# A change to a kernel

A Trainium2 kernel in Tile. Each change is traced through the code before it is run; then its result is given, and at the end why.

## The inputs

From the reference program:

~~~python
D_MODEL = 1024
BATCH = 1
SEQ = 512
DEPTH = 2
MEM_LEN = 256
D_FF = 2816
CONV_CH = 256
CONV_W = 31
SC_CH = 256
SC_W = 3
N_HEADS = 8
HEAD_DIM = 64
ATT_W = N_HEADS * HEAD_DIM
IDX_HEADS = 4
IDX_DIM = 64
TOPK_MAX = 256
Q_BLOCK = 128
ROPE_THETA = 10000.0
XA_HEADS = 4
XA_DIM = D_MODEL // XA_HEADS
MIX_W = CONV_CH + SC_CH + ATT_W
SPLIT_SIZES = (CONV_CH, CONV_CH,
               SC_CH, SC_CH, SC_CH,
               ATT_W, ATT_W, ATT_W,
               IDX_HEADS * IDX_DIM, IDX_DIM, IDX_HEADS)
N_IN = sum(SPLIT_SIZES)
SPLIT_POINTS = tuple(int(v) for v in np.cumsum(SPLIT_SIZES)[:-1])
IDX_SCALE = (IDX_HEADS ** -0.5) * (IDX_DIM ** -0.5)
RET_HEADS = 4
RET_QK_DIM = 64
RET_V_DIM = 128
RET_CHUNK = 128
DIFF_HEADS = 4
DIFF_HEAD_DIM = 64
DIFF_V_DIM = 2 * DIFF_HEAD_DIM
FFN_HIDDEN = ((int(math.ceil(8 * D_MODEL / 3)) + 255) // 256) * 256
NORM_EPS = 1e-6
RET_Q_W = RET_HEADS * RET_QK_DIM
RET_V_W = RET_HEADS * RET_V_DIM
DIFF_V_W = DIFF_HEADS * DIFF_V_DIM
def setup_inputs(seed=0):
    out = dict(first_inputs(seed))
    for name, value in second_inputs(seed + 1).items():
        if name != "x":
            out[name + "_2"] = value
    return out
def setup_inputs(seed=0):
    import zlib
    import numpy as np
    out = dict(_drawn_inputs(seed))
    spreads = {}
    factors = {'ffn1_norm': 3.291,
     'conf_ln_g': 4.903,
     'conf_ln_b': 4.841,
     'xa_norm': 8.0,
     'mem_norm': 8.0,
     'ffn2_norm': 5.337,
     'final_norm': 3.314,
     'ret_norm_2': 17.005,
     'diff_norm_2': 12.894,
     'ffn_norm_2': 2.979,
     'final_norm_2': 8.119}
    for name, (base, spread) in spreads.items():
        noise = np.random.default_rng([zlib.crc32(name.encode()), seed]).standard_normal(out[name].shape)
        drawn = base * np.exp(spread * noise) if base else spread * noise
        out[name] = __import__('jax').numpy.asarray(drawn.astype(out[name].dtype))
    for name, factor in factors.items():
        out[name] = (out[name] * factor).astype(out[name].dtype)
    return out
~~~

## The kernel

This version passes the check below. Parts that the changes do not touch are left out, as marked.

~~~python
import math
import os
from contextlib import ExitStack
import numpy as np
import concourse.bass as bass
from concourse import mybir
F32 = mybir.dt.float32
F32R = mybir.dt.float32r
I32 = mybir.dt.int32
AF = mybir.ActivationFunctionType
ALU = mybir.AluOpType
AX = mybir.AxisListType
P = 128
T = 512
D = 1024
KT = 8
F = 2816
FT = 22
MEM = 256
NB = 4
EPS = 1e-6
LN_EPS = 1e-5
NEG = -1.0e30
TAKEN = -3.0e38
TOPK = 128
PARTS = ((0, 12), (12, 10))
CHUNK = 1024
NA, NC, NRAW, NHL = 18, 26, 3, 3
def cut(K, N, kc, nc_, k_parts=None):
    out = []
    for k0, kn in k_parts or ((0, K // P),):
        for c0 in range(0, N, nc_):
            cn = min(nc_, N - c0)
            for k in range(k0, k0 + kn, kc):
                out.append((k, min(kc, k0 + kn - k), c0, cn))
    return out
def pack(W, pieces):
    return np.concatenate([
        W[k * P:(k + n) * P, c0:c0 + cn].reshape(n, P, cn).transpose(1, 0, 2).reshape(-1)
        for k, n, c0, cn in pieces])
GU_CUT = cut(D, 2 * F, 4, 256)
DN_CUT = cut(F, D, 4, 256, PARTS)
SQ_CUT = cut(D, D, 4, 256)
IDX_CUT = cut(D, 324, 2, 324)
TOK_CUT = cut(D, 512, 2, 512)
CONV_CUT = cut(D, 1280, 4, 256)
MK_CUT = SQ_CUT
MV_CUT = cut(D, D, 2, 512)
# ... lines 49 to 54 stand in the diff
    for k, kn, c0, cn in cuts:
        gs.setdefault(c0, []).append((at, k, kn, cn))
        at += P * kn * cn
    gs = list(gs.items())
    return [gs[:lead]] + [[g] for g in gs[lead:]]
def plan():
    def ffn(gu, dn):
        return [q for i in range(len(PARTS)) for q in ((gu, *GU_PART[i], 1), (dn, *DN_PART[i], 1))]
    out = []
    for l in range(2):
        out += ffn(f"ffn1_gu{l}", f"ffn1_down{l}")
        out += [(f"w_idx{l}", IDX_CUT, 0, 1), (f"w_k{l}", TOK_CUT, 0, 1), (f"w_q{l}", TOK_CUT, 0, 1), (f"w_v{l}", TOK_CUT, 0, 1),
                (f"w_conv{l}", CONV_CUT, 0, 1), (f"xa_wk{l}", MK_CUT, 0, 1), (f"xa_wv{l}", MV_CUT, 0, 1),
                (f"w_out{l}", SQ_CUT, 0, 2), (f"xa_wq{l}", SQ_CUT, 0, 1), (f"xa_wo{l}", SQ_CUT, 0, 2)]
# ... lines 69 to 75 stand in the diff
class Rows:
    def __init__(self, net, s, n, w=T, dt=F32R):
        self.per = 2 * T // w
        self.w = w
        self.tiles = [None] * ((n + self.per - 1) // self.per)
        self.net, self.s, self.dt = net, s, dt
    def slot(self, i):
        if self.tiles[i] is None:
            self.tiles[i] = self.net.C(self.s, [P, self.per, self.w], self.dt)
        return self.tiles[i]
    def __call__(self, j):
        return self.slot(j // self.per)[:, j % self.per]
class Two:
    def __init__(self, net, s, n, w=T):
        self.hi, self.lo = Rows(net, s + "h", n, w), Rows(net, s + "l", n, w)
class Norm:
    def __init__(self, net, g, first=None):
        self.net, self.g, self.first = net, g, first
        self.x = Two(net, "x", KT)
        self.S = self.S1 = None
    def feed(self, js):
        net, nc = self.net, self.net.nc
        for j in js:
            net.split(net.X[:, j], self.x.hi(j), self.x.lo(j), scale=self.g(j))
        for j in js:
            if self.S is None:
                self.S = net.A("S")
                nc.scalar.activation(out=self.S, in_=net.X[:, j], func=AF.Square)
            else:
                q = net.A("sq")
                nc.scalar.activation(out=q, in_=net.X[:, j], func=AF.Square)
                nc.vector.tensor_tensor(out=self.S, in0=self.S, in1=q, op=ALU.add)
            if self.first is not None:
                if self.S1 is None:
                    self.S1 = net.A("S1")
                    nc.scalar.activation(out=self.S1, in_=net.X[:, j], func=AF.Square, scale=self.first(j))
                else:
                    q = net.A("sq")
                    nc.scalar.activation(out=q, in_=net.X[:, j], func=AF.Square, scale=self.first(j))
                    nc.vector.tensor_tensor(out=self.S1, in0=self.S1, in1=q, op=ALU.add)
    def stats(self):
        net, nc = self.net, self.net.nc
        yield 3.0
        self.rcol = net.pool.tile([P, NB], F32, name=net.name("rcol"), tag="rcol", bufs=3)
        pc = net.columns(self.S)
        if self.first is None:
            net.rsqrt(pc, D, NB, self.rcol)
        else:
            pc1 = net.columns(self.S1)
            r1 = net.pool.tile([P, NB], F32, name=net.name("rcol"), tag="rcol", bufs=3)
            net.rsqrt(pc, D, NB, r1)
            v = net.small("v1", NB)
            nc.vector.tensor_tensor(out=v, in0=pc1, in1=r1, op=ALU.mult)
            nc.vector.tensor_tensor(out=v, in0=v, in1=r1, op=ALU.mult)
            net.rsqrt(v, D, NB, self.rcol)
            nc.vector.tensor_tensor(out=self.rcol, in0=self.rcol, in1=r1, op=ALU.mult)
# ... lines 132 to 134 left out
            for j in range(KT):
                x = net.X[:, j]
                nc.vector.scalar_tensor_tensor(out=x, in0=x, scalar=self.first(j), in1=RB1, op0=ALU.mult, op1=ALU.mult)
        yield 2.0
        self.RB = net.pool.tile([P, T], F32, name=net.name("RB"), tag="RB", bufs=1)
        net.spread(self.rcol, self.RB)
    def start(self):
        self.gen = self.net.spawn(self.stats())
    def ready(self):
        self.net.finish(self.gen)
        return self.rcol, self.RB
class Net:
    def __init__(self, ctx, tc, h):
        self.tc, self.nc, self.h = tc, tc.nc, h
        self.pool = ctx.enter_context(tc.tile_pool(name="sb", bufs=1))
        self.psum = ctx.enter_context(tc.tile_pool(name="ps", bufs=8, space=bass.MemoryType.PSUM))
# ... lines 151 to 153 left out
        self.todo = [(name, ps[i][0], ps[i][2], ps[i][3]) for name, cuts, at, lead in plan() for now in turns_of(cuts, at, lead)
                     for i in range(len(now[0][1])) for _, ps in now]
        self.ahead = []
    def name(self, s):
        self.n += 1
        return f"{s}_{self.n}"
    def const(self, shape, s, dt=F32):
        return self.pool.tile(shape, dt, name=s, tag=s, bufs=1)
    def A(self, s="a", shape=(P, T), dt=F32):
        return self.pool.tile(list(shape), dt, name=self.name(s), tag="A", bufs=NA)
    def C(self, s, shape, dt=F32R):
        return self.pool.tile(list(shape), dt, name=self.name(s), tag="C", bufs=NC)
    def small(self, s, n, bufs=24):
        return self.pool.tile([P, n], F32, name=self.name(s), tag="small", bufs=bufs)
    def bank(self, s="ps"):
        return self.psum.tile([P, T], F32, name=self.name(s), tag="ps", bufs=8)
    def spawn(self, gen, at=0.0):
        e = [gen, self.clk + at]
        self.bg.append(e)
        return e
# ... lines 174 to 179 left out
    def resume(self, e):
        try:
            e[1] = max(e[1], self.clk) + next(e[0])
        except StopIteration:
            self.bg = [x for x in self.bg if x is not e]
    def finish(self, e):
        while any(x is e for x in self.bg):
            n = min(self.bg, key=lambda x: x[1])
            self.clk = max(self.clk, n[1])
            self.resume(n)
    def flush(self):
        while self.bg:
            self.finish(self.bg[0])
    def mm(self, out, l, r, start, stop):
        self.nc.tensor.matmul(out, l, r, start=start, stop=stop)
        n = 1
        for d in r.shape[1:]:
            n *= d
        self.clk += max(0.107 if l.shape[-1] > 64 else 0.056, n / 2400.0) + 0.0025
    def mm3(self, out, lh, ll, rh, rl, start, stop):
# ... lines 200 to 205 stand in the diff
    def fetch(self, name, at, kn, cn):
        nc = self.nc
        sz = kn * cn
        raw = self.pool.tile([P, CHUNK], F32, name=self.name("wr"), tag="wraw", bufs=NRAW)
        src = self.h[name][at:at + P * sz].rearrange("(p s) -> p s", p=P)
        nc.sync.dma_start(raw[:, :sz], src)
        hi = self.pool.tile([P, CHUNK], F32R, name=self.name("wh"), tag="whi", bufs=NHL)
        lo = self.pool.tile([P, CHUNK], F32R, name=self.name("wl"), tag="wlo", bufs=NHL)
        nc.scalar.copy(hi[:, :sz], raw[:, :sz])
        eng = nc.gpsimd if name.startswith(LO_NAMES) else nc.vector
        eng.tensor_tensor(out=lo[:, :sz], in0=raw[:, :sz], in1=hi[:, :sz].bitcast(F32), op=ALU.subtract)
        v = "p (k c) -> p k c"
        return hi[:, :sz].rearrange(v, k=kn), lo[:, :sz].rearrange(v, k=kn)
    def look(self, n):
        while len(self.ahead) <= n and self.todo:
            p = self.todo.pop(0)
            self.ahead.append((p[:2], self.fetch(*p)))
    def piece(self, name, at):
        self.look(AHEAD)
        key, parts = self.ahead.pop(0)
        assert key == (name, at), (key, name, at)
        return parts
    def gemm_t(self, name, cuts, x, evac, n=T, at=0, lead=1, gate=None):
        for now in turns_of(cuts, at, lead):
            banks = [[self.bank() for _ in range(ps[0][3] // P)] for _, ps in now]
            for i in range(len(now[0][1])):
                if gate is not None:
                    gate(i)
                for (c0, ps), bk in zip(now, banks):
                    off, k0, kn, cn = ps[i]
                    wh, wl = self.piece(name, off)
                    for kk in range(kn):
                        k = k0 + kk
                        for t, b in enumerate(bk):
                            s = slice(t * P, (t + 1) * P)
                            self.mm3(b[:, :n], wh[:, kk, s], wl[:, kk, s], x.hi(k), x.lo(k),
                                     i == 0 and kk == 0, i == len(ps) - 1 and kk == kn - 1)
                        self.tick()
# ... lines 244 to 251 stand in the diff
                for kk in range(kn):
                    k = k0 + kk
                    for b in range(nblk):
                        s = slice(b * P, (b + 1) * P)
                        self.mm3(banks[b][:, :cn], x.hi(k)[:, s], x.lo(k)[:, s], wh[:, kk], wl[:, kk],
                                 i == 0 and kk == 0, i == len(ps) - 1 and kk == kn - 1)
                    self.tick()
            evac(c0, banks)
    def split(self, src, hi, lo, scale=None):
        nc = self.nc
        if scale is None:
            nc.scalar.copy(hi, src)
            nc.vector.tensor_tensor(out=lo, in0=src, in1=hi.bitcast(F32), op=ALU.subtract)
        else:
            nc.scalar.activation(out=hi, in_=src, func=AF.Copy, scale=scale)
            nc.vector.scalar_tensor_tensor(out=lo, in0=src, scalar=scale, in1=hi.bitcast(F32), op0=ALU.mult, op1=ALU.subtract)
    def rsqrt(self, src, n, w, out):
# ... lines 269 to 271 left out
        nc.scalar.activation(out=s, in_=src, func=AF.Sqrt, scale=1.0 / n, bias=self.eps)
        nc.vector.tensor_scalar(out=v, in0=src, scalar1=1.0 / n, scalar2=EPS, op0=ALU.mult, op1=ALU.add)
# ... lines 274 to 278 left out
        nc.vector.tensor_scalar(out=t, in0=t, scalar1=-0.5, scalar2=1.5, op0=ALU.mult, op1=ALU.add)
        nc.vector.tensor_tensor(out=out, in0=y, in1=t, op=ALU.mult)
    def columns(self, S):
        nb = S.shape[-1] // P
        pc = self.bank("pc")
# ... lines 284 to 287 left out
    def spread(self, rcol, out, nb=NB):
        pr = self.bank("pr")
        for b in range(nb):
            self.turn(pr[:, b * P:(b + 1) * P], rcol[:, b:b + 1].to_broadcast([P, P]))
        self.nc.scalar.copy(out, pr[:, :nb * P])
# ... lines 293 to 295 left out
    def add_x(self, norm, scale=None, last=True):
        def evac(c, banks):
            nc = self.nc
            for i, ps in enumerate(banks):
                x = self.X[:, c + i]
                if scale is None:
                    nc.vector.tensor_tensor(out=x, in0=ps, in1=x, op=ALU.add)
                else:
                    nc.vector.scalar_tensor_tensor(out=x, in0=ps, scalar=scale, in1=x, op0=ALU.mult, op1=ALU.add)
            if last and norm is not None:
                norm.feed([c, c + 1])
                if c == KT - 2:
                    norm.start()
        return evac
    def ffn(self, norm, nxt, wgu, wdn, scale):
        nc = self.nc
        for part, (f0, fn) in enumerate(PARTS):
            H = Two(self, "H", fn)
            def evac(c, banks, f0=f0, H=H):
                _, RB = norm.ready()
                f = c // 2 - f0
                g = self.A("g")
                nc.vector.tensor_tensor(out=g, in0=banks[0], in1=RB, op=ALU.mult)
                nc.scalar.activation(out=g, in_=g, func=AF.Silu)
                u = self.A("u")
                nc.vector.tensor_tensor(out=u, in0=banks[1], in1=RB, op=ALU.mult)
                nc.vector.tensor_tensor(out=u, in0=u, in1=g, op=ALU.mult)
                self.split(u, H.hi(f), H.lo(f))
            cuts, at = GU_PART[part]
            self.gemm_t(wgu, cuts, norm.x, evac, at=at)
            cuts, at = DN_PART[part]
            self.gemm_t(wdn, cuts, H, self.add_x(nxt, None if scale == 1.0 else scale, part == len(PARTS) - 1), at=at)
    def rope_tables(self):
        nc = self.nc
        pos = self.const([P, NB], "pos", I32)
        nc.sync.dma_start(pos, self.h["positions"])
        posf = self.small("posf", NB)
# ... lines 333 to 335 left out
        ang = self.A("ang", [P, NB, 32])
        for b in range(NB):
            nc.vector.tensor_scalar(out=ang[:, b], in0=inv, scalar1=posf[:, b:b + 1], scalar2=None, op0=ALU.mult)
        k = self.A("k", [P, NB, 32])
        M = 12582912.0
        nc.vector.tensor_scalar(out=k, in0=ang, scalar1=1.0 / (2 * math.pi), scalar2=M, op0=ALU.mult, op1=ALU.add)
# ... lines 342 to 361 left out
    def rope(self, src, b, nh, rcol, extra=0):
# ... lines 363 to 377 left out
        ps = self.bank("pt")
# ... lines 379 to 385 left out
    def mixer(self, l, norm, nxt):
# ... lines 387 to 390 left out
        K, Q = Two(self, "k", 4), Two(self, "q", 4)
        V = Two(self, "v", 4)
        masks = [self.causal[:, 384:]]
        works = []
        done = {}
        def index(rows):
# ... lines 397 to 401 left out
            for b in range(1, NB):
                nk = (b + 1) * P
                w = self.pool.tile([P, nk], F32, name=self.name("work"), tag=f"work{b}", bufs=1)
                qs = slice(b * P, (b + 1) * P)
# ... lines 406 to 429 left out
        def evac_idx(_, banks):
            rcol, _ = norm.ready()
# ... lines 432 to 443 left out
        def taker(dst, s):
            def evac(_, banks):
# ... lines 446 to 450 left out
        def evac_v(_, banks):
            for b, ps in enumerate(banks):
                self.split(ps, V.hi(b), V.lo(b), scale=norm.rcol[:, b:b + 1])
            self.finish(done["q"])
            done["v"] = True
        M, Y = Two(self, "m", 4), Two(self, "y", 4)
        done["Y"] = Y
        st = {}
# ... lines 459 to 512 left out
        def evac_conv(c, banks):
            RB = norm.RB
# ... lines 515 to 543 left out
        def gate(i):
            self.finish(done["dsa"] if i == 0 else done["conv"])
        class Both:
            hi = staticmethod(lambda k: Y.hi(k) if k < 4 else M.hi(k - 4))
            lo = staticmethod(lambda k: Y.lo(k) if k < 4 else M.lo(k - 4))
        self.gemm_t(f"w_out{l}", SQ_CUT, Both, self.add_x(nxt), lead=2, gate=gate)
    def dsa(self, Q, K, V, masks, Y):
# ... lines 551 to 553 left out
        def score(hd, b, e, at, sums):
            nk = (b + 1) * P
            s = slice(64 * (hd % 2), 64 * (hd % 2) + 64)
            qs = slice(b * P, (b + 1) * P)
# ... lines 558 to 567 left out
        def scores(hd):
            st = state[hd] = {}
# ... lines 570 to 577 left out
        def turns(hd):
            st = state[hd]
            st["big"] = [self.C("pt", [P, 4, 2, P]) for _ in range(2)]
            st["small"] = [self.A("pu", [P, 3 * P], F32R) for _ in range(2)]
            for b in (3, 2):
                pt = self.bank("ptr")
                for i in range(b + 1):
                    self.turn(pt[:, i * P:(i + 1) * P], st[b][:, i * P:(i + 1) * P])
                self.split(pt[:, :(b + 1) * P].rearrange("p (k c) -> p k c", c=P), st["big"][0][:, :b + 1, b - 2], st["big"][1][:, :b + 1, b - 2])
                yield 0
            pt = self.bank("ptr")
            for i in range(3):
                self.turn(pt[:, i * P:(i + 1) * P], st[1][:, i * P:(i + 1) * P])
            self.split(pt[:, :3 * P], *st["small"])
            yield 0
        def values(hd):
            st = state.pop(hd)
            pair = hd // 2
            if hd % 2:
                state["po", pair] = self.bank("po")
                rows, d = slice(0, P), slice(P * pair, P * pair + P)
            else:
                rows, d = slice(0, 64), slice(P * pair, P * pair + 64)
            po = state["po", pair]
            bh, bl = st["big"]
            sh, sl = st["small"]
            for kb in range(2):
                self.mm3(po[rows, kb * P:256], V.hi(kb)[:, d], V.lo(kb)[:, d], sh[:, 2 * P * kb:256 + P * kb], sl[:, 2 * P * kb:256 + P * kb], kb == 0, kb == 1)
            for kb in range(4):
                j = 0 if kb < 3 else 1
                r = [t[:, kb, j:].rearrange("p j c -> p (j c)") for t in (bh, bl)]
                self.mm3(po[rows, 256 + j * P:], V.hi(kb)[:, d], V.lo(kb)[:, d], r[0], r[1], kb == 0, kb == 3)
            if hd % 2 == 0:
                po = state.pop(("po", pair))
                self.split(po, Y.hi(pair), Y.lo(pair))
# ... lines 613 to 624 left out
    def memory_rows(self):
        raw = Rows(self, "mraw", KT, MEM, F32)
# ... lines 627 to 629 left out
    def memory_stats(self):
        nc = self.nc
        raw = self.memory_rows()
# ... lines 633 to 645 left out
    def memory_norm(self, l, G):
        nc = self.nc
        raw = self.memory_rows()
# ... lines 649 to 656 left out
    def memory(self, l, G):
        K = Two(self, "mk", KT, MEM)
        V = Two(self, "mv", 2, D)
        def evac_k(c, banks):
            for i, ps in enumerate(banks):
                self.split(ps[:, :MEM], K.hi(c + i), K.lo(c + i))
        def evac_v(c0, banks):
            for b, ps in enumerate(banks):
                self.split(ps, V.hi(b)[:, c0:c0 + T], V.lo(b)[:, c0:c0 + T])
        self.gemm_t(f"xa_wk{l}", MK_CUT, G, evac_k, n=MEM)
        self.gemm_tok(f"xa_wv{l}", MV_CUT, G, evac_v, nblk=2)
        self.memkv = K, V
    def cross(self, l, norm, nxt):
        nc = self.nc
        K, V = self.memkv
        heads = {}
        class O:
            hi = staticmethod(lambda k: heads[k // 2].hi(k % 2))
            lo = staticmethod(lambda k: heads[k // 2].lo(k % 2))
        def head(hd, q):
            yield 2.0
            pts = []
            for half in range(2):
                ps = self.bank("pcs")
                psv = ps.rearrange("p (b m) -> p b m", m=MEM)
                for bb in range(2):
                    b = 2 * half + bb
                    qs = slice(b * P, (b + 1) * P)
                    for i in range(2):
                        self.mm3(psv[:, bb], q.hi(i)[:, qs], q.lo(i)[:, qs], K.hi(2 * hd + i), K.lo(2 * hd + i), i == 0, i == 1)
# ... lines 687 to 691 left out
                for bb in range(2):
                    nc.scalar.activation(out=ev[:, bb], in_=psv[:, bb], func=AF.Exp, bias=nm[:, bb:bb + 1], accum_out=sums[:, bb:bb + 1])
# ... lines 694 to 696 left out
                pts.append(ev)
                yield 1.5
            yield 1.5
            th, tl = [], []
            for kb in range(2):
                pt = self.bank("pct")
                for b in range(NB):
                    self.turn(pt[:, b * P:(b + 1) * P], pts[b // 2][:, b % 2, kb * P:(kb + 1) * P])
                a, c = self.A("cth", dt=F32R), self.A("ctl", dt=F32R)
                self.split(pt, a, c)
                th.append(a)
                tl.append(c)
                yield 1.0
            yield 1.0
            heads[hd] = o = Two(self, "o", 2)
            for i in range(2):
                po = self.bank("pco")
                d = slice(256 * hd + 128 * i, 256 * hd + 128 * i + 128)
                for kb in range(2):
                    self.mm3(po, V.hi(kb)[:, d], V.lo(kb)[:, d], th[kb], tl[kb], kb == 0, kb == 1)
                self.split(po, o.hi(i), o.lo(i))
                yield 0.5
        gens = {}
        def evac(c, banks):
            hd = c // 2
            _, RB = norm.ready()
            q = Two(self, "cq", 2)
            for i, ps in enumerate(banks):
                t = self.A("cqt")
                nc.vector.scalar_tensor_tensor(out=t, in0=ps, scalar=0.0625, in1=RB, op0=ALU.mult, op1=ALU.mult)
                self.split(t, q.hi(i), q.lo(i))
            gens[hd] = self.spawn(head(hd, q))
        def gate(i):
            for hd in (2 * i, 2 * i + 1):
                self.finish(gens[hd])
        self.gemm_t(f"xa_wq{l}", SQ_CUT, norm.x, evac)
        self.gemm_t(f"xa_wo{l}", SQ_CUT, O, self.add_x(nxt), lead=2, gate=gate)
    def lam(self, l):
        nc = self.nc
        v = self.A("lam", [P, 4, 64])
        nc.sync.dma_start(v, self.h["lambdas"][l:l + 1].to_broadcast([P, 4, 64]))
        d = self.small("ld", 2)
        for i in range(2):
            p = self.A("lp", [P, 64])
            nc.vector.tensor_tensor(out=p, in0=v[:, 2 * i], in1=v[:, 2 * i + 1], op=ALU.mult)
            nc.vector.tensor_reduce(out=d[:, i:i + 1], in_=p, axis=AX.X, op=ALU.add)
# ... lines 743 to 745 left out
        nc.vector.scalar_tensor_tensor(out=out, in0=d[:, 0:1], scalar=init, in1=d[:, 1:2], op0=ALU.add, op1=ALU.subtract)
# ... lines 747 to 749 left out
    def block2(self, l, norm, nxt):
        nc = self.nc
        x = norm.x
        lam, dgain = self.lam(l)
        def t_evac(two):
            def evac(c, banks):
                _, RB = norm.ready()
                for i, ps in enumerate(banks):
                    t = self.A("t2")
# ... lines 759 to 779 stand in the diff
            pt = self.bank("pf")
            for i in range(4):
                self.turn(pt[:, i * P:(i + 1) * P], o[:, i * P:(i + 1) * P])
            s = slice(b * P, (b + 1) * P)
# ... lines 784 to 829 stand in the diff
                            break
            while "gate" not in done:
                yield 1.0
            done["fin"] = []
            for b in range(NB):
# ... lines 835 to 874 stand in the diff
                rs = self.small("rs", 2)
                nc.vector.reciprocal(out=rs, in_=sums)
                c1 = self.small("c1", 1)
                nc.vector.tensor_scalar(out=c1, in0=rs[:, 1:2], scalar1=lam, scalar2=-1.0, op0=ALU.mult, op1=ALU.mult)
                nc.scalar.activation(out=es[0][:, :nk], in_=es[0][:, :nk], func=AF.Copy, scale=rs[:, 0:1])
                nc.vector.scalar_tensor_tensor(out=es[0][:, :nk], in0=es[1][:, :nk], scalar=c1, in1=es[0][:, :nk], op0=ALU.mult, op1=ALU.add)
                st[b, hd] = es[0]
            def turns(b, hd):
                e = st[b, hd]
                pt = self.bank("ptr")
                for i in range(b + 1):
                    self.turn(pt[:, i * P:(i + 1) * P], e[:, i * P:(i + 1) * P])
                th, tl = self.A("th", dt=F32R), self.A("tl", dt=F32R)
                self.split(pt[:, :(b + 1) * P], th[:, :(b + 1) * P], tl[:, :(b + 1) * P])
# ... lines 889 to 918 stand in the diff
        n2 = Norm(self, self.gain("ffn_norm_2", l))
        cuts, at = WO2_PART[1]
        self.gemm_t(f"w_out_2{l}", cuts, Fd, self.add_x(n2), at=at)
        self.ffn(n2, nxt, f"w_gu_2{l}", f"w_down_2{l}", 1.0)
    def last(self):
        nc = self.nc
        g = self.gain("final_norm_2")
        rcol = self.small("rl", NB)
        self.rsqrt(self.columns(self.fin.S), D, NB, rcol)
        RB = self.A("RBl")
        self.spread(rcol, RB)
# ... lines 930 to 933 left out
    def run(self, stop=99):
        nc = self.nc
        self.X = self.const([P, KT, T], "X")
# ... lines 937 to 953 left out
        def later():
            yield 40.0
            self.causal = self.const([P, T], "causal")
# ... lines 957 to 962 left out
        self.spawn(later())
# ... lines 964 to 971 left out
        for i, (nm, l) in enumerate(names):
            if i + 1 < len(names):
                todo.append((nm, l, lambda: Norm(self, G(*names[i + 1]))))
        def mid():
# ... lines 976 to 979 left out
            return Norm(self, lambda j: t[:, j:j + 1], first=g1)
        norm = n0
        for i, (nm, l) in enumerate(names):
# ... lines 983 to 985 left out
            if nm == "ffn1_norm":
                self.ffn(norm, nxt, f"ffn1_gu{l}", f"ffn1_down{l}", 0.5)
            elif nm == "mix_norm":
                self.mixer(l, norm, nxt)
            elif nm == "xa_norm":
                self.cross(l, norm, nxt)
            else:
                self.ffn(norm, nxt, f"ffn2_gu{l}", f"ffn2_down{l}", 0.5)
            norm = nxt
            if i + 1 == stop:
                break
        else:
            nxt = Norm(self, G("attn_norm_2", 1))
            self.block2(0, norm, nxt if stop > 10 else None)
            if stop > 10:
                self.fin = Fin(self)
                self.block2(1, nxt, self.fin)
# ... lines 1003 to 1007 left out
class Fin(Norm):
    def __init__(self, net):
        self.net, self.S = net, None
    def feed(self, js):
        net, nc = self.net, self.net.nc
        for j in js:
            q = net.A("sq")
            nc.scalar.activation(out=q, in_=net.X[:, j], func=AF.Square)
            if self.S is None:
                self.S = q
            else:
                nc.vector.tensor_tensor(out=self.S, in0=self.S, in1=q, op=ALU.add)
    def start(self):
        pass
TOPK_STEP = 1.1
TAP_STEP = 0.8
# ... lines 1024 to 1032 stand in the diff
GAINS += [("final_norm", 0), ("final_norm_2", 0)]
def tables():
    q = np.arange(P)[:, None]
    c = np.arange(T)[None, :] - 384
    dist = (q - c).astype(np.float64)
    causal = np.where(dist >= 0, 0.0, NEG).astype(np.float32)
    alibi = np.stack([np.where(dist >= 0, -8.0 * 2.0 ** (-2 * (h + 1)) * dist, NEG) for h in range(4)], axis=1).astype(np.float32)
    gam = np.float32(1.0) - np.exp2(np.float32(-5.0) - np.arange(4, dtype=np.float32))
    rel = np.arange(T)[None, :] - np.arange(P)[:, None]
    decay = np.stack([np.where(rel >= 0, 0.125 * float(g) ** np.maximum(rel, 0), 0.0) for g in gam]).astype(np.float32)
    inv = np.float64(10000.0) ** (-np.arange(0, 64, 2, dtype=np.float64) / 64)
    inv = np.broadcast_to(inv.astype(np.float32), (P, 32)).copy()
    return dict(causal=causal, alibi=alibi, decay=decay, inv_freq=inv, ident=np.eye(P, dtype=np.float32))
def layout(a):
    out = {}
    def feat(v):
        return np.ascontiguousarray(v.reshape(v.shape[0] // P, P).T)
    def xt(v):
        return np.ascontiguousarray(v.T.reshape(KT, P, v.shape[0]).transpose(1, 0, 2))
    out["x"] = xt(a["x"][0])
    out["mem"] = xt(a["mem"][0])
    out["positions"] = np.ascontiguousarray(a["positions"][0].reshape(NB, P).T)
    out["gains"] = np.concatenate([feat(a[n][l] if a[n].ndim == 2 else a[n]) for n, l in GAINS], axis=1)
    out["head_gains"] = np.ascontiguousarray(np.concatenate([a["ret_norm_2"], a["diff_norm_2"]]).T)
    out["lambdas"] = np.ascontiguousarray(np.stack([a[f"lambda_{n}_2"] for n in ("q1", "k1", "q2", "k2")], axis=1))
    conv = np.zeros((2, P, 2, 40), np.float32)
    for l in range(2):
        for i in range(2):
            s = slice(i * P, (i + 1) * P)
            conv[l, :, i, :31] = a["conf_dw"][l][:, s].T
# ... lines 1063 to 1065 left out
            conv[l, :, i, 34:37] = a["sc_dw"][l][:, s].T
    out["conv"] = conv
    def pairs(g, u):
        return np.stack([g.reshape(D, FT, P), u.reshape(D, FT, P)], axis=2).reshape(D, 2 * F)
    for l in range(2):
        for n in ("ffn1", "ffn2"):
            out[f"{n}_gu{l}"] = pack(pairs(a[f"{n}_w_gate"][l], a[f"{n}_w_up"][l]), GU_CUT)
            out[f"{n}_down{l}"] = pack(a[f"{n}_w_down"][l], DN_CUT)
        w = a["w_in"][l]
        av, ag, bg, cg, bh, q, k, v, qi, ki, wi = np.split(w, np.cumsum([256, 256, 256, 256, 256, 512, 512, 512, 256, 64]), axis=1)
        out[f"w_idx{l}"] = pack(np.concatenate([qi, ki, wi], axis=1), IDX_CUT)
        out[f"w_q{l}"] = pack(q, TOK_CUT)
        out[f"w_k{l}"] = pack(k, TOK_CUT)
        out[f"w_v{l}"] = pack(v, TOK_CUT)
        out[f"w_conv{l}"] = pack(np.concatenate([ag, av, cg, bh, bg], axis=1), CONV_CUT)
        wo = a["w_out"][l]
        out[f"w_out{l}"] = pack(np.concatenate([wo[512:], wo[:512]]), SQ_CUT)
        out[f"xa_wq{l}"] = pack(a["xa_wq"][l], SQ_CUT)
        out[f"xa_wk{l}"] = pack(a["xa_wkv"][l][:, :D], MK_CUT)
        out[f"xa_wv{l}"] = pack(a["xa_wkv"][l][:, D:], MV_CUT)
        out[f"xa_wo{l}"] = pack(a["xa_wo"][l], SQ_CUT)
# ... lines 1087 to 1093 stand in the diff
        wo = a["w_out_2"][l]
        out[f"w_out_2{l}"] = np.concatenate([pack(wo[i:i + 512], WO2_PART[0][0]) for i in (0, 512)])
        out[f"w_gu_2{l}"] = pack(pairs(a["w_gate_2"][l], a["w_up_2"][l]), GU_CUT)
        out[f"w_down_2{l}"] = pack(a["w_down_2"][l], DN_CUT)
    out.update(tables())
    return out
def build(arrays, stop=99):
    import concourse.bacc as _bacc
# ... lines 1102 to 1104 left out
    for name, v in arrays.items():
        h[name] = nc.dram_tensor("in_" + name, v.shape, mybir.dt.from_np(v.dtype), kind="ExternalInput").ap()
    h["out"] = nc.dram_tensor("out_t", [P, KT, T], F32, kind="ExternalOutput").ap()
# ... lines 1108 to 1110 left out
def kernel(**inputs):
    from concourse.bass_utils import run_bass_kernel_spmd as _run
    arrays = layout({n: np.ascontiguousarray(v) for n, v in inputs.items()})
    nc = build(arrays)
    r = _run(nc, [{"in_" + n: v for n, v in arrays.items()}], core_ids=[0])
    o = r.results[0]["out_t"]
    return np.ascontiguousarray(o.transpose(2, 1, 0).reshape(1, T, D))
~~~

## The check

Each version is built for the chip and then run in the instruction-level simulator with its race detector on. The run must end, and the outputs must be finite and agree with the reference within bounds. A version can fail by a data race, a semaphore race, a deadlock, NaN or inf, wrong values, a read of memory that it has not written, or a refusal by the build. The simulator fills memory that was never written with NaN and refuses most reads of bytes that still belong to an earlier tile. Tile gives a tile its slot at its first write; tiles of one tag take their slots in the order in which the code first writes them, while other ready work may be reordered; a deadlock over slots is found when the kernel is built. The race detector takes semaphore waits and drains, with what follows from them, as order. Queue order serves between TensorE's matmuls and transposes, except in the row-tile case below; on another engine it does not order a compute instruction's write after an earlier compute instruction's read, whatever the distance. It also counts as data races, when nothing orders them, two engines on one PSUM bank and 32-partition quadrant, reads included; two matmuls from different row tiles of one tiling mode into one bank and quadrant; and two Pool instructions in which different Q7 cores both read or both write the same 16 partitions, the cores being counted from each operand's start partition. A wait on an engine's compute instruction covers its earlier compute instructions. Most reads of SBUF or PSUM bytes last written under another tensor's name are refused, padding included.

## Change 1, to the kernel above

~~~diff
--- before.py
+++ after.py
@@ -49,6 +49,7 @@
 RQK_CUT = cut(D, 512, 4, 256)
 GU_PART = [([c for c in GU_CUT if f0 * 256 <= c[2] < (f0 + fn) * 256], f0 * D * 256) for f0, fn in PARTS]
 DN_PART = [([(k - f0, kn, c0, cn) for k, kn, c0, cn in DN_CUT if f0 <= k < f0 + fn], f0 * P * D) for f0, fn in PARTS]
+HALVES = [(RQK_CUT[2 * i:2 * i + 2], 256 * D * i) for i in range(2)]
 WO2_PART = [(cut(512, D, 4, 256), 0), (cut(512, D, 4, 256), 512 * D)]
 def turns_of(cuts, at=0, lead=1):
     gs = {}
@@ -69,7 +70,7 @@
         out += ffn(f"ffn2_gu{l}", f"ffn2_down{l}")
     for l in range(2):
         out += [(f"w2_rqk{l}", RQK_CUT, 0, 1), (f"w2_rv{l}", TOK_CUT, 0, 1), (f"w2_rg{l}", TOK_CUT, 0, 1),
-                (f"w2_dq{l}", RQK_CUT, 0, 1), (f"w2_dk{l}", RQK_CUT, 0, 1), (f"w2_dv{l}", TOK_CUT, 0, 1),
+                *((f"w2_{s}{l}", *q, 1) for q in HALVES for s in ("dv", "dk", "dq")),
                 *((f"w_out_2{l}", *q, 1) for q in WO2_PART)]
         out += ffn(f"w_gu_2{l}", f"w_down_2{l}")
     return out
@@ -200,6 +201,10 @@
         self.mm(out, lh, rh, start, False)
         self.mm(out, lh, rl, False, False)
         self.mm(out, ll, rh, False, stop)
+    def mm3s(self, ps):
+        for i, (x, y) in enumerate(((0, 0), (0, 1), (1, 0))):
+            for out, *lr in ps:
+                self.mm(out, lr[x], lr[2 + y], i == 0, i == 2)
     def turn(self, out, src):
         self.nc.tensor.transpose(out, src, self.ident)
         self.clk += 0.109
@@ -244,8 +249,8 @@
             gate = None
             for (c0, ps), bk in zip(now, banks):
                 evac(c0 // P, bk)
-    def gemm_tok(self, name, cuts, x, evac, nblk=NB):
-        for (c0, ps), in turns_of(cuts):
+    def gemm_tok(self, name, cuts, x, evac, nblk=NB, at=0):
+        for (c0, ps), in turns_of(cuts, at):
             banks = [self.bank() for _ in range(nblk)]
             for i, (off, k0, kn, cn) in enumerate(ps):
                 wh, wl = self.piece(name, off)
@@ -759,21 +764,24 @@
                     nc.vector.tensor_tensor(out=t, in0=ps, in1=RB, op=ALU.mult)
                     self.split(t, two.hi(c + i), two.lo(c + i))
             return evac
-        def v_evac(two):
+        def v_evac(vs, nh):
             def evac(_, banks):
                 for b, ps in enumerate(banks):
-                    self.split(ps, two.hi(b), two.lo(b), scale=norm.rcol[:, b:b + 1])
+                    if vs[b] is None:
+                        vs[b] = self.C("vv", [P, 4, 2, P]) if nh == 4 else (self.C("vv", [P, 2, 2, 2, P]) if b % 2 == 0 else None)
+                    t = vs[b] if nh == 4 else vs[b - b % 2][:, b % 2]
+                    self.split(ps[:, :nh * P].rearrange("p (h d) -> p h d", d=P), t[:, :, 0], t[:, :, 1], scale=norm.rcol[:, b:b + 1])
             return evac
-        def finish(po, gain_col, two, b, gate=None):
+        def finish(raw, gain_col, two, b, gate=None):
             ss = self.small("ss", 4)
             junk = self.A("junk", [P, P])
             for hd in range(4):
-                nc.scalar.activation(out=junk, in_=po[:, hd * P:(hd + 1) * P], func=AF.Square, accum_out=ss[:, hd:hd + 1])
+                nc.scalar.activation(out=junk, in_=raw[:, hd * P:(hd + 1) * P], func=AF.Square, accum_out=ss[:, hd:hd + 1])
             r = self.small("r", 4)
             self.rsqrt(ss, 128, 4, r)
             o = self.A("o")
             v = "p (h d) -> p h d"
-            nc.vector.tensor_tensor(out=o.rearrange(v, d=P), in0=po.rearrange(v, d=P), in1=r.unsqueeze(2).to_broadcast([P, 4, P]), op=ALU.mult)
+            nc.vector.tensor_tensor(out=o.rearrange(v, d=P), in0=raw.rearrange(v, d=P), in1=r.unsqueeze(2).to_broadcast([P, 4, P]), op=ALU.mult)
             if gate is not None:
                 nc.vector.tensor_tensor(out=o, in0=o, in1=gate, op=ALU.mult)
             yield 4.0
@@ -784,46 +792,59 @@
             v = pt.rearrange(v, d=P)
             for i in range(2):
                 self.split(v[:, 2 * i:2 * i + 2], two.hi.slot(i)[:, :, s], two.lo.slot(i)[:, :, s], scale=gain_col)
-        QK, U = Two(self, "rqk", 4), Two(self, "rv", 4)
+        QK, U = Two(self, "rqk", 4), [None] * NB
         gate = Rows(self, "gate", 4, T, F32)
         O, Fd = Two(self, "ro", 4), Two(self, "do", 4)
         done = {}
+        def weigh(out, th, tl, v, start, stop):
+            self.mm(out, th, v, start, False)
+            self.mm(out[:, 0], tl, v[:, 0], False, stop)
         def g_evac(_, banks):
             for b, ps in enumerate(banks):
                 nc.scalar.activation(out=gate(b), in_=ps, func=AF.Silu, scale=norm.rcol[:, b:b + 1])
+            done["gate"] = True
         def ret():
             raws = Rows(self, "raw", NB, T, F32)
             ths = {}
-            def first(hd):
-                tab = self.A("tab")
-                nc.sync.dma_start(tab, self.h["decay"][hd])
-                s = slice(64 * (hd % 2), 64 * (hd % 2) + 64)
+            def first(i):
+                tabs = []
+                for hd in (2 * i, 2 * i + 1):
+                    tab = self.A("tab")
+                    nc.sync.dma_start(tab, self.h["decay"][hd])
+                    tabs.append(tab)
                 for kb in range(NB):
                     nq = T - kb * P
-                    ps = self.bank("prs")
                     ks = slice(kb * P, (kb + 1) * P)
-                    self.mm3(ps[:, :nq], QK.hi(2 + hd // 2)[s, ks], QK.lo(2 + hd // 2)[s, ks], QK.hi(hd // 2)[s, kb * P:], QK.lo(hd // 2)[s, kb * P:], True, True)
-                    e = self.A("re")
-                    nc.vector.tensor_tensor(out=e[:, :nq], in0=ps[:, :nq], in1=tab[:, :nq], op=ALU.mult)
-                    th, tl = self.A("rth", dt=F32R), self.A("rtl", dt=F32R)
-                    self.split(e[:, :nq], th[:, :nq], tl[:, :nq])
-                    ths[hd, kb] = th, tl
+                    pss = [self.bank("prs")[:, :nq] for _ in range(2)]
+                    self.mm3s([(pss[j], QK.hi(2 + i)[s, ks], QK.lo(2 + i)[s, ks], QK.hi(i)[s, kb * P:], QK.lo(i)[s, kb * P:])
+                               for j, s in enumerate((slice(0, 64), slice(64, P)))])
+                    yield RET_STEP / 2
+                    for j, ps in enumerate(pss):
+                        e = self.A("re")
+                        nc.vector.tensor_tensor(out=e[:, :nq], in0=ps, in1=tabs[j][:, :nq], op=ALU.mult)
+                        th, tl = self.A("rth", dt=F32R), self.A("rtl", dt=F32R)
+                        self.split(e[:, :nq], th[:, :nq], tl[:, :nq])
+                        ths[2 * i + j, kb] = th, tl
                     yield RET_STEP
-            def second(hd):
-                po = self.bank("pro")
-                d = slice(P * hd, P * hd + P)
+            def second(i):
                 for b in range(NB):
-                    o = po[:, b * P:(b + 1) * P]
-                    for kb in range(b + 1):
-                        ks = slice((b - kb) * P, (b - kb + 1) * P)
-                        th, tl = ths[hd, kb]
-                        self.mm3(o, th[:, ks], tl[:, ks], U.hi(kb)[:, d], U.lo(kb)[:, d], kb == 0, kb == b)
-                    nc.scalar.copy(raws(b)[:, d], o)
-                    yield RET_STEP / 2
-            for hd in range(5):
-                a = first(hd) if hd < 4 else iter(())
-                c = second(hd - 1) if hd else iter(())
-                for _ in range(4):
+                    po = self.bank("pro").rearrange("p (h t d) -> p h t d", t=2, d=P)
+                    for j in range(2):
+                        hd = 2 * i + j
+                        for kb in range(b + 1):
+                            ks = slice((b - kb) * P, (b - kb + 1) * P)
+                            th, tl = ths[hd, kb]
+                            weigh(po[:, j], th[:, ks], tl[:, ks], U[kb][:, hd], kb == 0, kb == b)
+                    o = raws(b)[:, 256 * i:256 * i + 256].rearrange("p (h d) -> p h d", d=P)
+                    nc.scalar.copy(o, po[:, :, 0])
+                    nc.vector.tensor_tensor(out=o, in0=po[:, :, 1], in1=o, op=ALU.add)
+                    if i == 1:
+                        done["raw", b] = True
+                    yield RET_STEP
+            for i in range(3):
+                a = first(i) if i < 2 else iter(())
+                c = second(i - 1) if i else iter(())
+                for _ in range(8):
                     for g in (a, c):
                         for d in g:
                             yield d
@@ -835,40 +856,29 @@
                 done["fin"].append(self.spawn(finish(raws(b), self.hg[:, l:l + 1], O, b, gate=gate(b))))
                 yield 1.5
         self.gemm_t(f"w2_rqk{l}", RQK_CUT, x, t_evac(QK))
-        self.gemm_tok(f"w2_rv{l}", TOK_CUT, x, v_evac(U))
+        self.gemm_tok(f"w2_rv{l}", TOK_CUT, x, v_evac(U, 4))
         done["ret"] = self.spawn(ret(), 2.0)
         self.gemm_tok(f"w2_rg{l}", TOK_CUT, x, g_evac)
-        done["gate"] = True
-        Q, K, V = Two(self, "dq", 4), Two(self, "dk", 4), Two(self, "dv", 4)
-        self.gemm_t(f"w2_dq{l}", RQK_CUT, x, t_evac(Q))
-        def evac_k(c, banks):
-            self.finish(done["ret"])
-            t_evac(K)(c, banks)
-        self.gemm_t(f"w2_dk{l}", RQK_CUT, x, evac_k)
-        for e in done["fin"]:
-            self.finish(e)
+        Q, K = Two(self, "dq", 4), Two(self, "dk", 4)
+        V = [[None] * NB, [None] * NB]
         tabs = Rows(self, "tabs", 4, T, F32)
-        def evac_v(c0, banks):
-            v_evac(V)(c0, banks)
-            for i in range(2):
-                nc.sync.dma_start(tabs.slot(i), self.h["alibi"][:, 2 * i:2 * i + 2])
-        self.gemm_tok(f"w2_dv{l}", TOK_CUT, x, evac_v)
-        def diff():
-            items = [(b, hd) for b in DIFF_ORDER for hd in range(4)]
+        draw = Rows(self, "draw", NB, T, F32)
+        fin = []
+        def diff(pair):
+            items = [(b, hd) for b in DIFF_ORDER for hd in (2 * pair, 2 * pair + 1)]
             st = {}
-            fin = []
             def scores(b, hd):
                 nk = (b + 1) * P
                 qs = slice(b * P, (b + 1) * P)
                 sums = self.small("sums", 2)
                 es = []
-                for j in range(2):
-                    s = slice(64 * j, 64 * j + 64)
-                    ps = self.bank("psc")
-                    self.mm3(ps[:, :nk], Q.hi(hd)[s, qs], Q.lo(hd)[s, qs], K.hi(hd)[s, :nk], K.lo(hd)[s, :nk], True, True)
+                pss = [self.bank("psc")[:, :nk] for _ in range(2)]
+                self.mm3s([(pss[j], Q.hi(hd)[s, qs], Q.lo(hd)[s, qs], K.hi(hd)[s, :nk], K.lo(hd)[s, :nk])
+                           for j, s in enumerate((slice(0, 64), slice(64, P)))])
+                for j, ps in enumerate(pss):
                     e = self.A("e")
                     nmax = self.small("nm", 1)
-                    nc.vector.tensor_tensor_reduce(out=e[:, :nk], in0=ps[:, :nk], in1=tabs(hd)[:, T - nk:], scale=-0.125, scalar=3.0e38,
+                    nc.vector.tensor_tensor_reduce(out=e[:, :nk], in0=ps, in1=tabs(hd)[:, T - nk:], scale=-0.125, scalar=3.0e38,
                                                    op0=ALU.add, op1=ALU.min, accum_out=nmax)
                     nc.scalar.activation(out=e[:, :nk], in_=e[:, :nk], func=AF.Exp, scale=-1.0, bias=nmax, accum_out=sums[:, j:j + 1])
                     es.append(e)
@@ -889,30 +899,50 @@
                 st[b, hd] = th, tl
             def values(b, hd):
                 th, tl = st.pop((b, hd))
-                if hd == 0:
-                    st["po", b] = self.bank("po")
+                j = hd % 2
+                if j == 0:
+                    st["po", b] = self.bank("po").rearrange("p (h t d) -> p h t d", t=2, d=P)
                 po = st["po", b]
-                d = slice(P * hd, P * hd + P)
                 for kb in range(b + 1):
                     ks = slice(kb * P, (kb + 1) * P)
-                    self.mm3(po[:, d], th[:, ks], tl[:, ks], V.hi(kb)[:, d], V.lo(kb)[:, d], kb == 0, kb == b)
-                if hd == 3:
-                    fin.append(self.spawn(finish(st.pop(("po", b)), dgain, Fd, b), 0.5))
+                    weigh(po[:, j], th[:, ks], tl[:, ks], V[pair][kb - kb % 2][:, kb % 2, j], kb == 0, kb == b)
+                if j:
+                    po = st.pop(("po", b))
+                    o = draw(b)[:, 256 * pair:256 * pair + 256].rearrange("p (h d) -> p h d", d=P)
+                    nc.scalar.copy(o, po[:, :, 0])
+                    nc.vector.tensor_tensor(out=o, in0=po[:, :, 1], in1=o, op=ALU.add)
+                    if pair:
+                        fin.append(self.spawn(finish(draw(b), dgain, Fd, b), 0.5))
             n = len(items)
-            for i in range(n + 4):
+            lag = DIFF_LAG
+            for i in range(n + 2 * lag):
                 if i < n:
                     scores(*items[i])
-                    yield DIFF_STEP
-                if 0 <= i - 2 < n:
-                    turns(*items[i - 2])
-                    yield DIFF_STEP
-                if 0 <= i - 4 < n:
-                    values(*items[i - 4])
-                    yield DIFF_STEP
+                    yield DIFF_STEP[pair]
+                if 0 <= i - lag < n:
+                    turns(*items[i - lag])
+                    yield DIFF_STEP[pair]
+                if 0 <= i - 2 * lag < n:
+                    values(*items[i - 2 * lag])
+                    yield DIFF_STEP[pair]
             for e in fin:
                 while any(e is z for z in self.bg):
                     yield 0.5
-        done["diff"] = self.spawn(diff(), 1.0)
+        for pair, (cuts, at) in enumerate(HALVES):
+            self.gemm_tok(f"w2_dv{l}", cuts, x, v_evac(V[pair], 2), at=at)
+            if pair == 0:
+                self.finish(done["ret"])
+            def evac_q(c, banks):
+                if pair:
+                    self.finish(done["diff"])
+                t_evac(Q)(c, banks)
+                nc.sync.dma_start(tabs.slot(pair), self.h["alibi"][:, 2 * pair:2 * pair + 2])
+            self.gemm_t(f"w2_dk{l}", cuts, x, t_evac(K), at=at)
+            if pair == 0:
+                for e in done["fin"]:
+                    self.finish(e)
+            self.gemm_t(f"w2_dq{l}", cuts, x, evac_q, at=at)
+            done["diff"] = self.spawn(diff(pair), 1.0)
         cuts, at = WO2_PART[0]
         self.gemm_t(f"w_out_2{l}", cuts, O, self.add_x(None, last=False), at=at)
         self.finish(done["diff"])
@@ -1024,9 +1054,10 @@
 TAPS = 26
 TAP_WAIT = True
 DSA_STEP = 1.2
-DIFF_STEP = 0.8
+DIFF_STEP = (1.5, 0.5)
+DIFF_LAG = 2
 DIFF_ORDER = (3, 2, 1, 0)
-RET_STEP = 2.0
+RET_STEP = 1.0
 LO_NAMES = ("w_k", "w_q", "w_v", "w_conv", "xa_wk", "xa_wv")
 AHEAD = 2
 GAINS = [(n, l) for n in ("ffn1_norm", "mix_norm", "xa_norm", "mem_norm", "ffn2_norm", "attn_norm_2", "ffn_norm_2") for l in range(2)]
@@ -1087,7 +1118,7 @@
         rq, rk, rv, rg, dq, dk, dv = np.split(a["w_in_2"][l], np.cumsum([256, 256, 512, 512, 512, 512]), axis=1)
         out[f"w2_dq{l}"] = pack(dq, RQK_CUT)
         out[f"w2_dk{l}"] = pack(dk, RQK_CUT)
-        out[f"w2_dv{l}"] = pack(dv, TOK_CUT)
+        out[f"w2_dv{l}"] = pack(dv, RQK_CUT)
         out[f"w2_rqk{l}"] = pack(np.concatenate([rq, rk], axis=1), RQK_CUT)
         out[f"w2_rv{l}"] = pack(rv, TOK_CUT)
         out[f"w2_rg{l}"] = pack(rg, TOK_CUT)
~~~

### Trace

1. Hunks in order.
 - `HALVES`: two 256-column halves of `RQK_CUT`, offsets 0 and 256·D.
 - `plan`: dv, dk, dq per half.
 - `mm3s`: interleaves two products over two row tiles.
 - `gemm_tok`: takes `at`.
 - `v_evac`: V goes into "C" tiles with hi and lo side by side.
 - `finish`: reads an SBUF tensor.
 - `weigh`: writes 256 columns of a bank.
 - `ret`: works on head pairs; tags A, C and ps.
 - `diff(pair)`: uses `draw`, `tabs`, halves of Q/K, and tag C.
 - Constants, and dv packed with `RQK_CUT`.

2. Do the weight pieces match? `RQK_CUT` is (0,4,0,256),(4,4,0,256),(0,4,256,256),(4,4,256,256). Half 1 starts after 8·128·256 = 256·D elements, which equals its `at`. The plan order dv, dk, dq per half equals the call order in `for pair, (cuts, at) in enumerate(HALVES)`. `pack(dv, RQK_CUT)` gives pieces of 4·256 = 1024 = `CHUNK`. The assert in `piece` holds.

3. `mm3s`: does it put two row tiles into one bank? `pss = [self.bank("prs")[:, :nq] for _ in range(2)]` gives each row tile its own bank. The terms are hi·hi, hi·lo, lo·hi, with start at i==0 and stop at i==2 for each bank. This is right.

4. `weigh`: the start on `out` covers both 128-column halves for one j. The start for j=1 clears the whole bank's bits, as the Trainium skill's PSUM page states, but head j=0 has finished accumulating and its data stays. Bank column 0 of a head holds th·vh + tl·vh, column 1 holds th·vl. `nc.scalar.copy(o, po[:, :, 0])` followed by an add that reads `o` orders the two engines on the bank. The add has one PSUM operand. Values are sound.

5. `v_evac`: nh=4 gives [P,4,2,P], 4 KiB, and nh=2 gives [P,2,2,2,P], 4 KiB, both the "C" slot size. For b=1, `vs[b - b % 2][:, b % 2]` is tile 0, written at b=0. The readers in `values` use the same index. Written before read.

6. `evac_q` runs `self.finish(done["diff"])` for pair 1 before Q is written, and at that point the entry is diff(0). `tabs.slot(pair)` is filled before `diff(pair)` is spawned. `draw(b)` receives both halves before `finish(draw(b), ...)`, which is spawned only under `if pair`. In order.

7. Tag C at the peak: x 8, O 4, V 2+2, K 2+2, Q 2, tabs 1, draw 2 = 25 of 26 while dk of pair 1 evacuates. Early on: x 8, QK 4, U 4, gate 2, raws 2, V 2 = 22. Count alone fits.

8. Tag A in `ret`, NA = 18. Before: 8 tiles of the earlier head, 8 of the current one, a tab and an `e`, 18 in all. Now one pair makes 2 heads · 4 kb · 2 = 16 tiles. first(0) peaks at: 14 earlier + e + th + tl, with both tabs by then read for the last time, = 17. It fits.

9. i=1, where first(1) alternates with second(0). Which of the 16 can go early? second's b=0 reads only kb=0, and `for kb in range(b + 1)` makes b=3 read every kb, so all 16 live until b=3. Round 1 of first(1) writes two `tab` tiles: 16+2 = 18, full. Round 2 writes `e = self.A("re")`, the 19th. Both tabs are still needed by later `e` writes, so only second(0) at b=3 frees a slot. b=3 is in round 4, after that `e` in code order.

10. Does that alone close a cycle? Not by itself: second(0) needs no new A tile, and ready work may pass the blocked `e`. So the PSUM order decides. Banks first written, in code order: kb0 scores 2 (round 1), pro b=0 (round 1), pro b=1 (round 2), kb1 scores 2 (round 3), pro b=2 (round 3), pro b=3 (round 4). The kb0 scores are read only by the blocked `e` writes, and so are the kb1 scores: 4 banks stuck.

11. The foreground gemm: `banks = [self.bank() for _ in range(nblk)]` with nblk=4 holds 4 banks from its first piece to `evac`. 4 + 2 + 2 = 8. pro b=2 has no bank until that gemm is evacuated. Can it be evacuated ahead of pro b=2? Its matmuls need only weight slots, but its evacuation first-writes C tiles: `gate(b)` in `g_evac`, or `self.C("vv", ...)` in the dv half. raws tile 1 is first written by `nc.scalar.copy(o, po[:, :, 0])` at b=2 in round 3, earlier in code order than that evacuation. Tiles of one tag are first written in code order, so the evacuation waits for raws tile 1, which waits for pro b=2, which waits for a bank that the evacuation holds.

12. Does round 3 fall inside a gemm? `ret` is spawned at +2.0 beside w2_rg, which lasts about 8·4·3·0.216 = 21 µs of `clk` with a tick per k at about 2.6 µs. first(0) takes 8 steps, and round 3 of i=1 ends at step 14. If `tick` resumes everything due, this lies within w2_rg. If it resumes one step per tick, steps 1–8 fall in w2_rg and steps 9–14 in the first six ticks of w2_dv, which again holds 4 banks and whose evacuation is a new C tile. The body of `tick` is left out, but both readings place it inside a 4-bank gemm. Only landing in `self.finish(done["ret"])`, after dv, would escape.

13. `diff` under the same test: `scores` uses its two banks without a yield, `po` holds one across steps, the foreground 4: 7 of 8. A tiles at lag 2 are about 10 plus the `finish` tiles. No trouble there.

14. Weighing: values, indices, row tiles and first writes hold. The slot cycle of steps 9–12 joins A (19 wanted of 18), the 8 banks and C order, and it would be found at build time, before any run. The residual doubt is the unseen `tick` schedule. The forecast is a deadlock over slots.

Verdict before the run: it deadlocks (chance of passing: 21 in 100).

### Result

The version deadlocked.

~~~text
DeadlockException: Deadlock detected!
Tile re_3170_17871 (needed by I-17872, InstTensorTensor from kernel.py::824) is waiting for a slot of tag 'A' of pool 'sb' (bufs=18); all of that tag's slots are held by rth_3129_17709, rth_3132_17715, rth_3137_17741, rth_3140_17747, rth_3148_17779, rth_3151_17785, rth_3156_17811, rth_3159_17817, rtl_3130_17710, rtl_3133_17716, rtl_3138_17742, rtl_3141_17748, rtl_3149_17780, rtl_3152_17786, rtl_3157_17812, rtl_3160_17818, tab_3164_17839, tab_3165_17841.
Tile pro_3182_17932 (needed by I-17933, InstMatmult from kernel.py::195) is waiting for a slot of tag 'ps' of pool 'ps' (bufs=8); all of that tag's slots are held by prs_3166_17843, prs_3167_17844, prs_3180_17924, prs_3181_17925, ps_3117_17673, ps_3118_17674, ps_3119_17675, ps_3120_17676.
Tile wh_3219_18103 (needed by I-18105, InstTensorCopy from kernel.py::219) is waiting for a slot of tag 'whi' of pool 'sb' (bufs=3); all of that tag's slots are held by wh_3162_17823, wh_3177_17885, wh_3197_17972.
Tile wr_3279_18397 (needed by I-18398, InstDMACopy from kernel.py::216) is waiting for a slot of tag 'wraw' of pool 'sb' (bufs=3); all of that tag's slots are held by wr_3218_18101, wr_3265_18307, wr_3270_18355.
If the tiles on a line above must be live at the same time, raise bufs= for their tag or give some of them another tag.
  line 1145, in kernel: nc = build(arrays)
  line 1139, in build: with _tile.TileContext(nc) as tc, ExitStack() as ctx:
~~~

## Trying a fix

Step 9 names the fault, and steps 10 and 11 its spread. `re_3170` is the nineteenth tile of tag A, behind eight `rth`, eight `rtl` and the two `tab` tiles. `pro_3182` is second(0)'s b=2 bank, behind four `prs` and four foreground `ps` banks.

~~~diff
--- before.py
+++ after.py
@@ -828,5 +828,5 @@
                     yield RET_STEP
             def second(i):
-                for b in range(NB):
+                for b in reversed(range(NB)):
                     po = self.bank("pro").rearrange("p (h t d) -> p h t d", t=2, d=P)
                     for j in range(2):
@@ -846,5 +846,5 @@
                 c = second(i - 1) if i else iter(())
                 for _ in range(8):
-                    for g in (a, c):
+                    for g in (c, a):
                         for d in g:
                             yield d
~~~

With `b` descending, each step of second(0) is the last reader of four `th`/`tl` tiles, and it now precedes the step of first(1). In code order A holds 14 after the tabs, then at most 15; first(0) still peaks at 17 of 18. Banks reach 7 of 8, tag C stays within 26. Sums keep their order. What remains is a hidden second fault, perhaps in `weigh`, whose second 128 columns never see a stop, or in the unseen lines. Chance of passing: 83 in 100.

The patched version passed the check.

The pass confirms that the patch frees slots of 'A' in time; it was not run on a chip. It cures the fault: it reorders steps, adds no wait and keeps head pairs and overlap. The hunks were not tested apart, but by count the reversal alone still reaches 19. "then at most 15" holds for kb=0 to kb=2 of first(1): its kb=3 peaks at 17 as well.

## Why change 1 failed

Tiles of one tag are first written in code order, and a slot is freed only after its tile's last reader; the first half of that rule comes from the check's description. Before the change, one head at a time protected these lines: 8 older tiles, 6 newer, `e`, `th` and `tl` made 17 at the peak, `tab` having been read for the last time by the write of that `e`, with one `prs` per kb, so no `e` depended on a later b.

On a chip. The build stops while the instructions are being ordered, so no program exists and nothing reaches a chip.

The trace in hindsight. Steps 9 to 11 decided it, and they hold. Step 8 counts the old version one too high: when the last `th` and `tl` are written, `tab` has had its last read, so the peak was 17 and not 18.

Step 12 rested on the left-out body of `tick` and kept two readings open. The names in the message favour the first: the four held `ps_` banks were named just before pair 0's tiles, so the stall likely met w2_rg, not w2_dv. Step 11's link through the order of 'C' fits the message but is not printed in it. Step 13's claim about `diff` is supported by the patched version, which keeps those lines and passed.

To carry over. When a producer and consumer that alternate are regrouped from one head to two, recount the tiles still live when the next group starts. If the next write exceeds `bufs`, check whether the step that frees a slot also needs a bank, while banks stay held because only the blocked write reads them. Running the consumer in the order that frees tiles soonest, ahead of the producer's step, can keep the regrouping.
